# A change to a kernel

A Trainium2 kernel in Tile. Each change is traced through the code before it is run; then its result is given, and at the end why.

## The inputs

From the reference program:

~~~python
D_MODEL = 1024
BATCH = 1
SEQ = 1024
DEPTH = 2
CTX_LEN = 256
GRID_W = 64
N_MIXERS = 3
EPS = 1e-6
D_FF = 4 * D_MODEL
ATTN_HEADS = 8
ATTN_HD = D_MODEL // ATTN_HEADS // 2
ATTN_VD = 2 * ATTN_HD
QK_COLS = ATTN_HEADS * 2 * ATTN_HD
V_COLS = ATTN_HEADS * ATTN_VD
Q_BLOCK = 128
ROPE_BASE = 10000.0
S5_GROUP = 16
S5_GROUPS = D_MODEL // S5_GROUP
S5_STATE = 64
S5_CHUNK = 128
LRU_BW = 256
LRU_WIDTH = ((4 * D_MODEL // 3 + LRU_BW - 1) // LRU_BW) * LRU_BW
LRU_BLOCKS = LRU_WIDTH // LRU_BW
LRU_C = 8.0
CONV_W = 4
CONV_LEFT = 2
kernel_name = "hybrid_diffattn_s5_rglru_ctxprefix"
~~~

The reference program's inputs, by name, type and shape:

~~~text
x: float32 [1, 1024, 1024]
c: float32 [1, 1024]
ctx: float32 [1, 256, 1024]
c_ctx: float32 [1024]
ada_w: float32 [2, 1024, 6144]
ada_b: float32 [2, 6144]
norm_g: float32 [2, 4, 1024]
mlp_w1: float32 [2, 1024, 4096]
mlp_w2: float32 [2, 4096, 1024]
attn_w_qkv: float32 [1, 1024, 3072]
attn_w_o: float32 [1, 1024, 1024]
attn_lambda: float32 [1, 4, 64]
attn_subln: float32 [1, 128]
s5_a_re: float32 [1, 2, 64, 64]
s5_a_im: float32 [1, 2, 64, 64]
s5_b_re: float32 [1, 2, 64, 64, 16]
s5_b_im: float32 [1, 2, 64, 64, 16]
s5_c_re: float32 [1, 2, 64, 16, 64]
s5_c_im: float32 [1, 2, 64, 16, 64]
s5_log_dt: float32 [1, 2, 64]
s5_d: float32 [1, 1024]
s5_w_glu: float32 [1, 1024, 2048]
lru_w_in: float32 [0, 1024, 3072]
lru_conv_w: float32 [0, 4, 1536]
lru_conv_b: float32 [0, 1536]
lru_w_gate: float32 [0, 2, 2, 6, 256, 256]
lru_b_gate: float32 [0, 2, 2, 1536]
lru_a_param: float32 [0, 2, 1536]
lru_w_out: float32 [0, 1536, 1024]
~~~

## The kernel

This version passes the check below. Parts that the changes do not touch are left out, as marked.

~~~python
import numpy as np
import concourse.bass as bass
import concourse.tile as tile
from concourse import mybir
F32 = mybir.dt.float32
F32R = mybir.dt.float32r
I32 = mybir.dt.int32
AF = mybir.ActivationFunctionType
ALU = mybir.AluOpType
AX = mybir.AxisListType
KB = 256
EPS = 1e-6
# ... lines 13 to 52 left out
class Prog:
# ... lines 54 to 66 left out
    def fv(self, off, *dims):
        return self.view(self.F, off, dims)
    def rv(self, off, *dims):
        return self.view(self.R, off, dims)
    def hv(self, off, *dims):
        return self.view(self.H, off, dims)
    def wv(self, off, *dims):
        return self.view(self.W, off, dims)
# ... lines 75 to 87 left out
    def stages(self, fns, gap=None):
        at = max([self.epi_at] + [at + len(f) for at, f in self.epi]) if gap is None else self.epi_at
        self.epi.append((at, list(fns)))
        self.epi_at = at + (gap or 1)
    def advance(self, n=1000):
        while n and self.epi:
            i = min(range(len(self.epi)), key=lambda j: self.epi[j][0])
            at, fns = self.epi[i]
            self.note("epi")
            fns.pop(0)()
            self.epi[i] = (at + 1, fns)
            if not fns:
                self.epi.pop(i)
            n -= 1
    def mm3(self, out, ah, al, bh, bl, first, last):
# ... lines 103 to 105 left out
        mm(out, al, bh, start=False, stop=last)
# ... lines 107 to 123 left out
    def rms(self, src, junk, n=1024):
        nc = self.nc
        st = self.stat.next()
        nc.scalar.activation(junk, src, AF.Square, accum_out=st[:, 0:1])
# ... lines 128 to 130 left out
    def setup(self):
# ... lines 132 to 137 left out
        rows, rows2, rows3 = self.fv(0, 128), self.fv(0.5, 128)[0:96], self.fv(1, 128)[0:64]
# ... lines 139 to 147 left out
        self.dma(rows[0:8, :], I["c"].rearrange("o (k p) -> (o k) p", p=128))
        self.dma(rows[8:16, :], I["c_ctx"].rearrange("(k p) -> k p", p=128))
        b = self.misc.next()
        nc.tensor.transpose(b[:, 0:16], rows[0:16, :], self.ident[0:16, 0:16])
# ... lines 152 to 199 left out
    def ada_half(self, l, seg, half, acc):
        nc = self.nc
        self.note("ada")
        for kk in range(4):
            w = shaped(self.raw.next(), (2, 512))
            c0 = 1024 * seg + 512 * half
# ... lines 206 to 214 left out
        m = self.modc[:, l, seg, :, 4 * half : 4 * half + 4]
        nc.vector.tensor_tensor(m, acc[:, 0:128].rearrange("p (j r) -> p r j", j=4)[:, 0:2], m, ALU.add)
        if seg == 1:
            nc.vector.tensor_scalar(m, m, 1.0, None, ALU.add)
            nc.vector.tensor_tensor(m, m, bcast(self.ng[:, l, 0, 4 * half : 4 * half + 4], 1, 2), ALU.mult)
# ... lines 220 to 247 left out
    def hgroups(self):
        return [(self.hv(0, 8, 512), self.hv(16, 8, 512)),
                (self.hv(32, 8, 512), self.hv(48, 8, 512)),
                (self.hv(64, 8, 256), self.hv(72, 8, 256))]
    def to_feature(self, tiles, A, B, hi, lo, banks, tmps, k, eng=None):
# ... lines 253 to 255 left out
        for i, t in enumerate(tiles):
            nc.tensor.transpose(b[:, 128 * i : 128 * i + 128], t[:, 128 * k : 128 * k + 128], self.ident)
        t = tmps.next()[:, 0:n]
        nc.vector.tensor_scalar(t, b[:, 0:n], A[:, k : k + 1], B[:, k : k + 1], ALU.mult, ALU.add)
        self.split(hi[:, k, :], lo[:, k, :], t, eng or nc.gpsimd)
    PAIRS = ((0, 1), (2, 3), (4,))
    def v_norm(self, g):
        tiles = []
        self.note("xnorm")
        xs = [self.xs.next() for _ in self.PAIRS[g]]
        for pr, x in zip(self.PAIRS[g], xs):
            self.pair_dma((self.I["x"][0], self.I["ctx"][0]), pr, x)
        for x in xs:
            for sl in range(2):
                r = self.rms(x[:, sl], self.f0(4.5, 1024))
                self.nc.gpsimd.tensor_scalar(x[:, sl], x[:, sl], r, 1.0, ALU.mult, ALU.mult)
                tiles.append(x[:, sl])
        return tiles
    def phase_v(self):
        nc, I = self.nc, self.I
        self.xs = Ring([self.f0(8.5 + 8 * i, 2, 1024) for i in range(4)] + [self.fv(0, 2, 1024)])
        tmps = [Ring([v(o, 512), v(o + 2, 512)]) for v, o in ((self.fv, 0), (self.wv, 12), (self.wv, 12))]
        self.hT = self.hgroups()
        A, B = self.modc[:, 0, 1], self.modc[:, 0, 0]
# ... lines 280 to 296 left out
        def feature(g, k, eng=None):
            self.note("feat")
            m = 1 if g == 2 else 0
            self.to_feature(tiles[g], A[:, m], B[:, m], self.hT[g][0], self.hT[g][1], banks[g], tmps[g], k, eng)
# ... lines 301 to 313 left out
        for half in range(2):
            for seg in (1, 0):
                self.ada_half(0, seg, half, self.bank(5 if seg else 7))
            kk = range(2 * half, 2 * half + 2)
            weights(load(self.raw, 0, kk), kk, [nc.vector if half else nc.gpsimd] * 2)
        self.raw = Ring([self.wv(4 * i, 1024) for i in range(3)])
# ... lines 320 to 327 left out
        tiles.append(self.v_norm(1))
# ... lines 329 to 333 left out
        tiles.append(self.v_norm(2))
        raws = load(Ring([self.f0(32.5, 1024), self.f0(36.5, 1024)]), 1, (3, 2))
        tok = [(g, i) for g in range(3) for i in range(len(self.G_TILES[g]))]
        for nb in range(2):
            for n, (g, i) in enumerate(tok[4 * (1 - nb) :]):
# ... lines 339 to 361 left out
    def proj_weights(self, h, T):
# ... lines 363 to 366 left out
        def split(half):
            hi, lo = self.wr.next()
            self.split(hi, lo, raw[:, 4 * half : 4 * half + 4], self.nc.gpsimd)
# ... lines 370 to 439 left out
    def maxima(self, u, p, sm):
        ts = self.nc.vector.tensor_scalar
        if u == 0:
            for t in range(2):
                for c in range(2):
                    i = 512 * t + 256 * c
                    ts(p[c][:, 256 * t : 256 * t + 256], self.PS[:, i : i + 256], 1.0, None, ALU.mult, ALU.min,
                       accum_out=sm[:, 2 * t + c : 2 * t + c + 1])
        else:
            for c in range(2):
                ts(p[c], self.PS[:, 1280 * c : 1280 * c + 1280], 1.0, None, ALU.mult, ALU.min, accum_out=sm[:, c : c + 1])
    def exps(self, u, c, p, sm, s0, sn):
        nc = self.nc
        if u == 0:
            for t in range(2):
                x = p[c][:, 256 * t : 256 * t + 256]
                nc.scalar.activation(x, x, AF.Exp, bias=sm[:, 2 * t + c : 2 * t + c + 1], scale=-1.0,
                                     accum_out=(sn if c else s0)[:, t : t + 1])
        else:
            nc.scalar.activation(p[c], p[c], AF.Exp, bias=sm[:, c : c + 1], scale=-1.0,
                                 accum_out=sn[:, 0:1] if c else s0[:, u + 1 : u + 2])
# ... lines 461 to 498 left out
    def b_start(self):
        self.rq, self.rs, self.rc = self.fv(0, 512), self.fv(2, 512), self.fv(4, 512)
        self.cosT, self.sinT = self.wv(8, 1024), self.wv(12, 1024)
        self.raw = Ring([self.wv(0, 1024), self.wv(4, 1024)])
# ... lines 503 to 523 left out
    def phase_b(self):
# ... lines 525 to 530 left out
        self.raw = Ring([self.wv(0, 1024)])
# ... lines 532 to 553 left out
        def values(h, pair, n):
            V = loaded[h, "v"]
            last = 2 if pair == 0 else 10
            for kt in range(4 * n, min(4 * n + 4, last)):
                self.mm3(pb[:, 0:256], V[0][:, kt], V[1][:, kt], self.wT[0][:, kt], self.wT[1][:, kt],
                         kt == 0, kt == last - 1)
# ... lines 560 to 577 left out
        nob, nrb = self.wv(4, 256), self.wv(5, 256)
        nhi, nlo = self.wv(6, 256).bitcast(F32R), self.wv(7, 256).bitcast(F32R)
# ... lines 580 to 587 left out
        def norm_pair(h, pair):
            nc.vector.scalar_tensor_tensor(nob, nob, self.sg, nrb, ALU.mult, ALU.mult)
            self.split(nhi, nlo, nob, nc.gpsimd)
            for j, t in enumerate((nhi, nlo)):
                self.dma(self.on[h, j, :, 256 * pair : 256 * pair + 256], t.bitcast(F32))
        cols7 = ((2, 0), (0, 0), (0, 256), (1, 0), (1, 256))
        buf6 = [(nob, nrb), (self.wv(6, 256), self.wv(7, 256))]
# ... lines 595 to 623 left out
        wraw6 = [shaped(self.wv(x, 1024), (2, 512)) for x in (0, 8, 12)]
# ... lines 625 to 668 left out
        with self.manual():
            for n in range(72 + 5):
# ... lines 671 to 707 left out
                for f in todo7:
                    f.pop(0)()
                    if f:
                        run7.append(f)
# ... lines 712 to 754 left out
                if pv:
                    self.note("pairout")
                    pair_out(*pv)
                    sums.append((n + 1, lambda a=pv: pair_sums(*a)))
                    if pv[0] == 7 and pv[1] < 4:
                        tail.append((n + 1, pv[1]))
# ... lines 761 to 773 left out
                if front and u % 2 == 0:
                    todo.append((n + 2, h, pair))
# ... lines 776 to 790 left out
                if tail and tail[0][0] == n:
                    run7.append(list(norm7(tail.pop(0)[1])))
            run7.append(list(norm7(4)))
# ... lines 794 to 817 left out
    def s5_prep(self):
# ... lines 819 to 822 left out
        fv = self.f0
# ... lines 824 to 887 left out
        def to_cols(rows, T, c0, n):
            for i in range(0, n, 4):
                b = self.misc.next()
                m = min(4, n - i)
                for j in range(m):
                    nc.tensor.transpose(b[:, 128 * j : 128 * j + 128],
                                        rows[:, i + j].rearrange("p a b -> p (a b)"), self.ident)
# ... lines 895 to 920 left out
        half = lambda h: r1[:, :, h].rearrange("p c q -> p q c")
        tt(ta, br, crb, ALU.mult)
        tt(tb, bi, cib, ALU.mult)
        tt(half(0), ta, tb, ALU.subtract)
# ... lines 925 to 927 left out
        tt(half(1), ta, tb, ALU.add)
# ... lines 929 to 952 left out
        for j, p in enumerate((pr, pi)):
# ... lines 954 to 1012 left out
    def s5_toeplitz(self, o):
# ... lines 1014 to 1018 left out
        for q in range(4):
            k = self.fv(o + 0.25 + 2.25 * (q % 2), 2, 15, 16)
            f0 = self.fv(o + 4.75 + 0.25 * (q % 2), 2, 16)
            ys = slice(2 * q, 2 * q + 2)
            kk = k.rearrange("p y m c -> p y (m c)")
            self.dma(kk[:, :, 0:128], kv[1][:, ys])
            self.dma(kk[:, :, 128:240], kv[0][:, ys, 16:128])
            self.dma(f0, kv[0][:, ys, 0:16])
# ... lines 1027 to 1030 left out
            self.dma(self.ktd.rearrange("(y g) c n -> (g c) y n", g=8)[:, ys], kk)
# ... lines 1032 to 1037 left out
    def s5_phases(self, o):
        nc = self.nc
        g = nc.gpsimd.tensor_tensor
        B, P, P16 = (self.fv(x, *d).bitcast(I32) for x, d in ((o, (128, 16)), (o + 8, (128,)), (o + 8.5, (128,))))
# ... lines 1042 to 1052 left out
        fill(B, 16, P)
        g(P16, B[:, :, 8], B[:, :, 8], ALU.add)
        self.dma(self.ptd[:, 5 * KB : 13 * KB], B.rearrange("p a b -> p (a b)"))
        yield
        A = self.fv(o, 128, 10).bitcast(I32)
        fill(A, 10, P16)
        self.dma(self.ptd[:, 0 : 5 * KB], A.rearrange("p a b -> p (a b)"))
        yield
    def phase_c(self):
# ... lines 1062 to 1064 left out
        G = [self.fv(44, 1024), self.fv(48, 1024)]
        for m in range(2):
            self.row_bc(G[m], 0, 2, m)
        xs = Ring([self.wv(0, 1024), self.wv(4, 1024), self.fv(52, 1024)])
        self.raw = Ring([self.wv(8, 1024), self.wv(12, 1024)])
# ... lines 1070 to 1072 left out
        A, B = self.modc[:, 0, 4], self.modc[:, 0, 3]
# ... lines 1074 to 1076 left out
        def finish(g, i, y):
            m = 1 if g == 2 else 0
            x, r = xs.next(), [None, None]
            a, b = t[i][:, 0:512], t[i][:, 512:1024]
            def s0():
                self.tile_dma(x0, i, x)
                st = self.stat.next()
                nc.scalar.activation(b, y, AF.Square, accum_out=st[:, 1:2])
                nc.scalar.activation(b, a, AF.Square, accum_out=st[:, 0:1])
# ... lines 1086 to 1089 left out
            def s1():
                nc.vector.scalar_tensor_tensor(b, y, r[0], G[m][:, 512:1024], ALU.mult, ALU.mult)
                nc.vector.scalar_tensor_tensor(a, a, r[0], G[m][:, 0:512], ALU.mult, ALU.mult)
# ... lines 1093 to 1098 left out
            self.stages((s0, s1, s2, s3), 2)
        def feature(g, k):
            m = 1 if g == 2 else 0
            return lambda: self.to_feature([t[i] for i in self.G_TILES[g]], A[:, m], B[:, m], self.hT[g][0],
# ... lines 1103 to 1105 left out
        for nb in range(2):
# ... lines 1107 to 1115 left out
            for g in order:
# ... lines 1117 to 1128 left out
                if nb:
                    self.stages([feature(g, k) for k in range(8)])
        self.advance()
    def mlp(self, l, hT, hid, hid4, wr, yacc, tmps, plan, nbg, last, done):
# ... lines 1133 to 1147 left out
            self.split(h, lo, r, eng)
            return h, lo
        def up(hid, g, w, c):
            n = 128 * len(tiles[g])
            self.note(f"up{g}")
            b = mb.next()[:, 0:n]
            for k in range(8):
                self.mm3(b, w[0][:, k], w[1][:, k], hT[g][0][:, k], hT[g][1][:, k], k == 0, k == 7)
            def square():
                self.note("sq")
                t = tmps.next()[:, 0:n]
                nc.scalar.activation(t, b, AF.Relu)
                nc.vector.tensor_tensor(t, t, t, ALU.mult)
                self.split(hid[0][:, c : c + n], hid[1][:, c : c + n], t)
            return square
        def down(hid, i, c, w, first):
            y = yb.next()
            self.note(f"down{i}")
            tk = slice(c, c + 128)
            for nb in range(2):
                n = slice(512 * nb, 512 * nb + 512)
                for j, h in enumerate(hid):
                    self.mm3(y[:, n], h[0][:, tk], h[1][:, tk], w[j][0][:, n], w[j][1][:, n], j == 0, j == len(hid) - 1)
            if first:
                return lambda: nc.vector.tensor_copy(yacc[i], y)
            return lambda: nc.vector.tensor_tensor(yacc[i], y, yacc[i], ALU.add)
        for f, groups in plan:
            if f == 0 and groups == (1,):
                self.advance()
            wu = [load1(2 * f + j) for j in range(2)]
            wd = [load2(2 * f + j) for j in range(2)]
            for j in range(2):
                for g in groups:
                    up(hid[j], g, wu[j], 128 * tiles[g][0])()
                    self.advance(2)
                self.step(nbg)
            for g in groups:
                for i in tiles[g]:
                    down(hid, i, 128 * i, wd, f == 0)()
                    self.advance(2)
        if l == 0:
            self.drain()
            self.raw = Ring([self.fv(x, 1024) for x in (44, 48, 52)])
        for gs in last:
            wu = [load1(28 + j) for j in range(4)]
            for g in gs:
                for j in range(4):
                    up(hid4[g][j], g, wu[j], 0)()
                    self.advance(2)
            wd = [load2(28 + j) for j in range(4)]
            if l == 0 and 1 in gs:
                raws = [self.raw.next() for _ in range(3)]
                for k in range(3):
                    self.ada_load(raws[k], 1, 2, k)
            for g in sorted(gs):
                for i in tiles[g]:
                    down(hid4[g], i, 128 * (i - tiles[g][0]), wd, False)()
                    done(i)
                    self.advance(2)
        if l == 0:
            for k in range(8):
                self.note("ada")
                self.ada_product(raws[k % 3], k, self.bank(7))
                if k < 5:
                    self.ada_load(raws[k % 3], 1, 2, k + 3)
        self.advance()
    def mlp0(self):
        self.last = []
        hid = [(self.rv(10 * j, 1280), self.rv(5 + 10 * j, 1280)) for j in range(2)]
        wr = Ring([(self.rv(20 + 8 * i, 1024), self.rv(24 + 8 * i, 1024)) for i in range(4)])
        self.yacc = [self.fv(4 * i, 1024) for i in range(10)]
        tmps = Ring([self.fv(40, 512), self.fv(42, 512)])
        self.raw = Ring([self.wv(4 * (i ^ 2), 1024) for i in range(4)])
        acc = self.bank(3)
        self.bg += [self.ada(0, 5, acc), self.rows_out(0, acc)] + [self.ada(1, seg, acc) for seg in (0, 1, 3)] + [self.rows_out(1, acc), self.s5_matrices(44, acc),
                                                                  self.s5_toeplitz(44), self.s5_phases(44)]
        plan = [(0, (2, 0)), (1, (2, 0)), (0, (1,)), (1, (1,))] + [(f, (2, 0, 1)) for f in range(2, 14)]
        hid4 = [[(self.rv(4 * j, 512), self.rv(4 * j + 2, 512)) for j in range(4)]] * 2
        hid4.append([(v(x, 256), v(x + 1, 256)) for v, x in ((self.rv, 16), (self.rv, 18), (self.hv, 28), (self.hv, 30))])
        self.mlp(0, self.hT, hid, hid4, wr, self.yacc, tmps, plan, 6, ((0,), (2, 1)), self.mlp0_done)
# ... lines 1228 to 1241 stand in the diff
        return self.hv({7: 32, 8: 64, 9: 68}.get(i, 4 * i), 1024).bitcast(F32)
    def m0_pair(self, i, junk):
        nc = self.nc
        v, pool = nc.vector, nc.gpsimd
        G, A, B = self.m0rows
# ... lines 1247 to 1257 stand in the diff
            self.rsqrt_guess(r, var, tmp)
# ... lines 1259 to 1274 stand in the diff
        G, A, B = self.m0rows
        y, x, junk = self.yacc[i], self.m0x(i), self.PS[:, 1536:2048]
        st = self.tl.next()
        ms, half, var, r, tmp = (st[:, j : j + 1] for j in range(5))
        def squares(row):
            def run():
                for h in range(2):
                    nc.scalar.activation(junk, y[:, 512 * h : 512 * h + 512], AF.Square, accum_out=half if h else ms)
                pool.tensor_tensor(w, y, row, ALU.mult)
            return run
        def guess():
            v.tensor_tensor(ms, ms, half, ALU.add)
            v.tensor_scalar(var, ms, 1.0 / 1024, EPS, ALU.mult, ALU.add)
            self.rsqrt_guess(r, var, tmp)
        def residual():
            self.rsqrt_newton(r, var, tmp)
            v.scalar_tensor_tensor(y, w, r, x, ALU.mult, ALU.add)
        def modulate():
            self.rsqrt_newton(r, var, tmp)
            v.scalar_tensor_tensor(y, w, r, B, ALU.mult, ALU.add)
        return [squares(G), guess, residual, squares(A), guess, modulate]
    def rms2(self, src):
        nc = self.nc
        st = self.stat.next()
        for h in range(2):
            nc.scalar.activation(self.bank(3), src[:, 512 * h : 512 * h + 512], AF.Square, accum_out=st[:, h : h + 1])
        nc.vector.tensor_tensor(st[:, 0:1], st[:, 0:1], st[:, 1:2], ALU.add)
        nc.vector.tensor_scalar(st[:, 1:2], st[:, 0:1], 1.0 / 1024, EPS, ALU.mult, ALU.add)
        self.rsqrt(st[:, 2:3], st[:, 1:2], st[:, 3:4])
        return st[:, 2:3]
    def s5(self):
        nc = self.nc
        v, act, pool, mm = nc.vector, nc.scalar, nc.gpsimd, nc.tensor.matmul
        U = shaped(self.U[:, 0 : 64 * 192], (64, 192))
        ggs = [self.view(self.U, 48, (8, 8, 16)), self.fv(38, 8, 8, 16)]
        u = self.fv(36, 4, 8, 16)
        r8 = self.r8
        At, Bt = self.fv(42.5, 128, 10).bitcast(I32), self.fv(47.5, 128, 16).bitcast(I32)
        A0, B0 = self.hv(36, 2, 4, 10).bitcast(I32), self.hv(37, 2, 4, 16).bitcast(I32)
        phs = [(self.fv(x, 4, 160), self.fv(x + 2.5, 4, 160)) for x in (0, 24.5, 7.5)]
        ts = [[(self.fv(x, 4, 160), self.fv((29.5, 20)[d], 4, 160)) for x in ((5, 12.5), (15, 17.5))[d]] for d in range(2)]
        cs = [[(self.fv(x, 4, 128), self.fv(y, 4, 128)) for x, y in (((5, 32), (12.5, 34)), ((15, 22.5), (17.5, 22.5)))[d]]
              for d in range(2)]
        slots = []
        for b in (self.hv(64, 4096).bitcast(F32), self.wv(0, 4096)):
            slots.append((shaped(b[:, 0:1536], (2, 4, 192)), shaped(b[:, 1536:2560], (2, 4, 128)),
                          shaped(b[:, 2560:3072], (4, 128)), shaped(b[:, 3072:4096], (2, 4, 128)), b))
        gT = self.gT = self.hgroups()[0:2]
        raws4 = [self.view(self.U, 4 * k, (1024,)) for k in range(8)]
        raws5 = [self.fv(x, 1024) for x in (43, 47, 51, 8, 0)] + [self.view(self.U, 32 + 4 * k, (1024,)) for k in range(3)]
        def load_x(n):
            self.dma(slots[n % 2][4][:, 0:1536], self.recd[n, :, 0:1536])
        def load_w(n):
            b = slots[n % 2][4]
            self.dma(b[:, 1536:3072], self.recd[n, :, 1536:3072])
            for h in range(2):
                self.dma(b[64 * h : 64 * h + 64, 3072:4096], self.recd[n, 64 - 64 * h : 128 - 64 * h, 1536:2560])
        def transposed(pr, q):
            y = self.fv(8 * pr, 2, 1024).rearrange("p s (g c) -> p g s c", c=16)[:, 16 * q : 16 * q + 16]
            c0 = 0 if pr == 4 else 32 + 32 * pr
            v.transpose(U[:, 16 * q : 16 * q + 16, c0 : c0 + 32], y)
        def phase(n, d):
            x0, P = 64 * d + 4 * n, phs[(2 * n + d) % 3][0].bitcast(I32)
            a, b = (At[:, x0 : x0 + 4], Bt[:, x0 : x0 + 4]) if n else (A0[:, d], B0[:, d])
            pool.tensor_tensor(P.rearrange("p x (a b) -> p x a b", b=16), bcast(a, 3, 16), bcast(b, 2, 10), ALU.add)
        def trig(n, d):
            Ps, Pc = phs[(2 * n + d) % 3]
            act.activation(Pc, Ps.bitcast(I32), AF.Sin, scale=0.5 * UNPHASE)
            act.activation(Ps, Ps.bitcast(I32), AF.Sin, scale=UNPHASE)
            act.activation(Pc, Pc, AF.Square)
            act.activation(Pc, Pc, AF.Copy, scale=-2.0, bias=1.0)
        def xbank(n, d, j):
            b = 1024 * ((4 * n + 2 * d + j) % 3)
            return self.PS[:, b : b + 1024]
        def inputs(n, d):
            X = slots[n % 2][0]
            cols = slice(0, 160) if d == 0 else slice(32, 192)
            for j in range(2):
                b = xbank(n, d, j)
                for i in range(4):
                    o = 512 * (i // 2) + 160 * (i % 2)
                    mm(b[:, o : o + 160], X[:, d, i, 64 * j : 64 * j + 128], U[:, 4 * n + i, cols], start=True, stop=True)
        def rotate(n, d):
            (Ps, Pc), (t1, t2) = phs[(2 * n + d) % 3], ts[d][n % 2]
            for j, (t, P) in enumerate(((t1, Pc), (t2, Ps))):
                b = xbank(n, d, j)
                x = bass.AP(b.tensor, b.offset + (159 if d else 0),
                            [list(b.ap[0]), [512, 2], [160, 2], [-1 if d else 1, 160]])
                four = lambda a: a.rearrange("p (a b) n -> p a b n", b=2)
                v.tensor_tensor(four(t), x, four(P), ALU.mult)
        def scan(n, d):
            t1, t2 = ts[d][n % 2]
            x0 = 64 * d + 4 * n
            for i in range(4):
                v.tensor_tensor_scan(t2[:, i], r8[:, x0 + i : x0 + i + 1].to_broadcast([128, 160]), t1[:, i], 0.0,
                                     ALU.mult, ALU.add)
        def back(eng, n, d, j):
            Ps, Pc = phs[(2 * n + d) % 3]
            o = cs[d][n % 2][j]
            if d:
                o = bass.AP(o.tensor, o.offset + 127, [list(o.ap[0]), [128, 4], [-1, 128]])
            h = slice(31, 159)
            eng.tensor_tensor(o, ts[d][n % 2][1][:, :, h], (Ps if j else Pc)[:, :, h], ALU.mult)
        def outputs(n):
            X, W1, T, W2, _ = slots[n % 2]
            for i in range(4):
                o = self.bank(6 + n % 2)[:, 128 * i : 128 * i + 128]
                mm(o, U[:, 4 * n + i, 32:160], T[:, i], start=True, stop=False)
                for d in range(2):
                    for j, W in enumerate((W1, W2)):
                        mm(o, cs[d][n % 2][j][:, i], W[:, d, i], start=False, stop=d == 1 and j == 1)
        def tr(kb, g, b):
            for i in range(4):
                nc.tensor.transpose(b[:, 128 * i : 128 * i + 128], ggs[kb % 2][:, 4 * g + i].rearrange("p g c -> p (g c)"), self.ident)
        def tr_out(kb, g, b):
            hi, lo = gT[g][0][:, kb], gT[g][1][:, kb]
            act.activation(hi, b, AF.Copy, scale=0.5)
# ... lines 1392 to 1413 stand in the diff
            act.activation(U[:, 0:16, 160:192], U[:, 0:16, 0:32], AF.Copy)
            phase(0, 0)
            phase(0, 1)
            trig(0, 0)
            load_x(1)
            load_w(1)
            for n in range(19):
                run, m = n < 16, n - 2
                gelu = 0 <= m < 16
                bank, other = self.bank(6 + n % 2), self.bank(7 - n % 2)
                y = shaped(bank, (4, 8, 16))
                lo = tr_out((n - 4) // 2, n % 2, other) if n >= 4 else None
                if 1 <= n <= 16:
                    back(pool, n - 1, 1, 1)
                if gelu:
                    act.activation(u, y, AF.Square, scale=float(np.sqrt(0.044715)))
                if run:
                    trig(n, 1)
                    inputs(n, 0)
                if 0 < n < 15:
                    phase(n + 1, 0)
                if run:
                    rotate(n, 0)
                if lo:
                    lo()
                if gelu:
                    v.scalar_tensor_tensor(u, u, 1.0, y, ALU.add, ALU.mult)
                    act.activation(u, u, AF.Tanh, scale=float(np.sqrt(2.0 / np.pi)))
                if run:
                    inputs(n, 1)
                    t1, t2 = ts[0][n % 2]
                    pool.tensor_tensor(t1, t1, t2, ALU.add)
                if gelu:
                    pool.tensor_scalar(u, u, 1.0, 1.0, ALU.mult, ALU.add)
                if 0 < n < 15:
                    trig(n + 1, 0)
                if run:
                    scan(n, 0)
                    if n == 0:
                        fill((4, 1), (4, 2), (4, 3))
                        act.activation(U[:, 16:64, 160:192], U[:, 16:64, 0:32], AF.Copy)
                        phase(1, 0)
                        trig(1, 0)
                    rotate(n, 1)
                if gelu:
                    gv = ggs[m // 2 % 2].rearrange("p t g c -> p g t c")
                    v.tensor_tensor(gv[:, 4 * (m % 2) : 4 * (m % 2) + 4], u, y, ALU.mult)
                if run:
                    back(v, n, 0, 0)
                    back(pool, n, 0, 1)
                    t1, t2 = ts[1][n % 2]
                    v.tensor_tensor(t1, t1, t2, ALU.add)
                    scan(n, 1)
                    back(v, n, 1, 0)
                if n == 0:
                    v.tensor_copy(self.adat, self.bank(7)[:, 0:256])
                if n == 16:
                    self.ada_cols(1, 2, self.bank(5))
                    for k, w in enumerate(raws4):
                        self.ada_product(w, k, self.bank(3))
                if 1 <= n <= 16:
                    outputs(n - 1)
                if n + 1 < 16:
                    phase(n + 1, 1)
                if 3 <= n < 19:
                    tr((n - 3) // 2, 1 - n % 2, bank)
                if n == 13:
                    for k, w in enumerate(raws4):
                        self.ada_load(w, 1, 4, k)
                if n == 15:
                    for k, w in enumerate(raws5):
                        self.ada_load(w, 1, 5, k)
                if n == 17:
                    self.ada_end(1, 4, self.bank(3))
                    for k, w in enumerate(raws5):
                        self.ada_product(w, k, self.bank(5))
                if n + 2 < 16:
                    load_x(n + 2)
                if 1 <= n and n + 1 < 16:
                    load_w(n + 1)
            tr_out(7, 1, bank)()
            self.ada_end(1, 5, self.bank(5))
    def glu(self):
# ... lines 1497 to 1499 left out
        G = self.fv(32, 1024)
        for _ in self.rows_out(1, self.bank(3)):
            pass
        self.row_bc(G, 1, 2, 0)
# ... lines 1504 to 1506 left out
        self.raw = Ring([self.wv(4 * i, 1024) for i in range(4)])
        self.hT = self.gT
        spare = [self.hv(64 + 4 * i, 1024).bitcast(F32) for i in range(4)]
        halves = [shaped(self.hv(64 + 8 * i, 2048).bitcast(F32), (2, 1024))[:, :, 512:1024] for i in range(2)]
        self.act_set("natural_log_exp_and_others")
        for g in range(2):
# ... lines 1513 to 1533 left out
            if g == 0:
                self.glu_done(0, y1, G, spare, tmps, Ring([self.bank(6), self.bank(7)]))
        self.advance()
        self.glu_done(1, y1, G, [self.fv(36, 1024), self.wv(0, 1024)] + halves, tmps, Ring([self.bank(3)]))
    def glu_done(self, g, y1, G, xs, tmps, tb):
        nc = self.nc
        A, B = self.modc[:, 1, 4, 0], self.modc[:, 1, 3, 0]
        def finish(t, x):
# ... lines 1542 to 1547 left out
            def s1():
                nc.vector.scalar_tensor_tensor(y, y, r[0], G, ALU.mult, ALU.mult)
# ... lines 1550 to 1555 left out
            self.stages((s0, s1, s2, s3), 1)
        tiles = range(4 * g, 4 * g + 4)
        for t, x in zip(tiles, xs):
            finish(t, x)
        self.stages([lambda k=k: self.to_feature([y1[t] for t in tiles], A, B, self.hT[g][0], self.hT[g][1], tb, tmps, k)
                     for k in range(8)])
    def mlp1(self):
        self.raw = Ring([self.wv(4 * i, 1024) for i in range(1, 4)])
        hid = [(self.hv(64 + 8 * j, 1024), self.hv(68 + 8 * j, 1024)) for j in range(2)]
# ... lines 1565 to 1567 left out
        self.xs = Ring([self.fv(32, 1024), self.fv(36, 1024)])
        plan = [(0, (0,)), (1, (0,)), (0, (1,)), (1, (1,))] + [(f, (0, 1)) for f in range(2, 14)]
        hid4 = [[(self.hv(64 + 4 * j, 512), self.hv(66 + 4 * j, 512)) for j in range(4)]] * 2
        self.mlp(1, self.hT, hid, hid4, wr, self.yacc, tmps, plan, 0, ((0,), (1,)), self.mlp1_done)
    def mlp1_done(self, t):
        nc = self.nc
        G, y = self.wv(0, 1024), self.yacc[t]
        if t == 0:
            self.row_bc(G, 1, 5, 0)
        x = self.xs.next()
        self.dma(x, self.xc[t])
        r = self.rms2(y)
        nc.vector.scalar_tensor_tensor(y, y, r, G, ALU.mult, ALU.mult)
        nc.gpsimd.tensor_tensor(y, x, y, ALU.add)
        self.dma(self.out[0].rearrange("(c t) d -> t c d", t=8)[t], y)
    def run(self):
        tc = self.tc
        pool = lambda name, **kw: tc.tile_pool(name=name, bufs=1, **kw)
        with pool("cst") as self.cst, pool("psp", space=bass.MemoryType.PSUM) as psp, \
# ... lines 1587 to 1603 left out
            self.raw = Ring([self.wv(4 * i, 1024) for i in range(4)])
            self.misc = Ring([self.bank(i) for i in range(6, 8)])
            with pool("r0") as rp, pool("fc") as cp:
                self.R, self.F = rp.tile([128, 59 * KB], F32R, name="R0"), cp.tile([128, 8 * KB], F32, name="FC")
                with pool("f0") as fp:
# ... lines 1609 to 1613 left out
                    self.raw = Ring([self.wv(4 * i, 1024) for i in range(4)] + [self.f0(24.5 + 4 * i, 1024) for i in range(4)])
                    self.mark("V")
                    self.phase_v()
                self.mark("B")
# ... lines 1618 to 1623 left out
                if self.stop == "B":
                    return
            with pool("f2") as fp:
                self.F = fp.tile([128, 56 * KB], F32, name="F2")
                with pool("r2") as rp:
                    self.R = rp.tile([128, 52 * KB], F32R, name="R2")
                    self.raw = Ring([self.wv(4 * i, 1024) for i in range(4)])
# ... lines 1631 to 1654 left out
            with pool("r4") as rp, pool("f4") as fp:
# ... lines 1656 to 1659 left out
                if self.stop == "G":
# ... lines 1661 to 1678 left out
def kernel(**inputs):
# ... lines 1680 to 1688 left out
    with tile.TileContext(nc, **TILE_KW) as tc:
        Prog(tc, aps, out).run()
    r = _run(nc, [arrays], core_ids=[0])
    return r.results[0]["out_x"]
~~~

## The check

Each version is built for the chip and then run in the instruction-level simulator with its race detector on. The run must end, and the outputs must be finite and agree with the reference within bounds. A version can fail by a data race, a semaphore race, a deadlock, NaN or inf, wrong values, a read of memory that it has not written, or a refusal by the build. The simulator fills memory that was never written with NaN and refuses most reads of bytes that still belong to an earlier tile. Tile gives a tile its slot at its first write; tiles of one tag take their slots in the order in which the code first writes them, while other ready work may be reordered; a deadlock over slots is found when the kernel is built.

## Change 1, to the kernel above

~~~diff
--- before.py
+++ after.py
@@ -1228,14 +1228,16 @@
     def mlp0_done(self, i):
         if i in (0, 8):
             m = i // 8
-            rows = ((self.wv(12, 1024), self.hv(72, 1024).bitcast(F32), self.hv(76, 1024).bitcast(F32)) if m else
-                    (self.wv(0, 1024), self.wv(4, 1024), self.wv(8, 1024)))
+            rows = ([self.hv(x, 1024).bitcast(F32) for x in (40, 72, 76)] if m else
+                    [self.wv(x, 1024) for x in (0, 4, 8)])
             for t, (l, seg) in zip(rows, ((0, 5), (1, 1), (1, 0))):
                 self.row_bc(t, l, seg, m)
             self.m0rows = rows
         self.tile_dma(self.xa, i, self.m0x(i))
         if i > 7:
-            self.last.append(self.m0_last(i, self.fv(40, 1024) if i == 9 else self.wv(0, 1024)))
+            fns = self.m0_last(i, self.fv(40, 1024) if i == 9 else self.wv(12, 1024))
+            self.stages(fns[0:3], 1)
+            self.last.append(fns[3:])
         elif i % 2:
             self.stages(self.m0_pair(i - 1, self.PS[:, 1536:2048]), 2)
     def m0x(self, i):
@@ -1247,11 +1249,14 @@
         ys, xs = [self.yacc[i], self.yacc[i + 1]], [self.m0x(i), self.m0x(i + 1)]
         st = self.tl.next()
         ms, half, var, r, tmp = (st[:, 2 * j : 2 * j + 2] for j in range(5))
-        def squares():
-            for j, y in enumerate(ys):
-                for h in range(2):
-                    nc.scalar.activation(junk, y[:, 512 * h : 512 * h + 512], AF.Square,
-                                         accum_out=(half if h else ms)[:, j : j + 1])
+        def squares(row):
+            def run():
+                for j, y in enumerate(ys):
+                    for h in range(2):
+                        nc.scalar.activation(junk, y[:, 512 * h : 512 * h + 512], AF.Square,
+                                             accum_out=(half if h else ms)[:, j : j + 1])
+                    pool.tensor_tensor(y, y, row, ALU.mult)
+            return run
         def guess():
             v.tensor_tensor(ms, ms, half, ALU.add)
             v.tensor_scalar(var, ms, 1.0 / 1024, EPS, ALU.mult, ALU.add)
@@ -1259,16 +1264,13 @@
         def residual():
             self.rsqrt_newton(r, var, tmp)
             for j, y in enumerate(ys):
-                v.scalar_tensor_tensor(y, y, r[:, j : j + 1], G, ALU.mult, ALU.mult)
-                pool.tensor_tensor(y, xs[j], y, ALU.add)
-            for j, y in enumerate(ys):
+                v.scalar_tensor_tensor(y, y, r[:, j : j + 1], xs[j], ALU.mult, ALU.add)
                 self.tile_dma(self.xb, i + j, y, store=True)
         def modulate():
             self.rsqrt_newton(r, var, tmp)
             for j, y in enumerate(ys):
-                v.scalar_tensor_tensor(y, y, r[:, j : j + 1], A, ALU.mult, ALU.mult)
-                (v if j else pool).tensor_tensor(y, y, B, ALU.add)
-        return [squares, guess, residual, squares, guess, modulate]
+                v.scalar_tensor_tensor(y, y, r[:, j : j + 1], B, ALU.mult, ALU.add)
+        return [squares(G), guess, residual, squares(A), guess, modulate]
     def m0_last(self, i, w):
         nc = self.nc
         v, pool = nc.vector, nc.gpsimd
@@ -1392,22 +1394,20 @@
             return lambda: v.scalar_tensor_tensor(lo, b, 0.5, hi.bitcast(F32), ALU.mult, ALU.subtract)
         for t, c0, w in ((A0, 0, 10), (B0, 5 * KB, 16)):
             self.dma(t, self.ptd[:, c0 : c0 + 128 * w].rearrange("p (d x w) -> p d x w", d=2, w=w)[:, :, 0:4])
-        load_x(0)
-        load_w(0)
         def fill(*todo):
             for a in todo:
                 transposed(*a)
-        s6, s7 = self.last
-        for f in s6[0:3] + s7[0:1] + s6[3:4] + s7[1:2]:
-            f()
+        s8, s9 = self.last
+        load_x(0)
         fill(*((0, q) for q in range(4)))
         fill((1, 0), (2, 0), (3, 0))
-        for f in s7[2:3] + s6[4:6] + s7[3:4]:
+        for f in s8 + s9[0:1]:
             f()
         fill(*((pr, q) for pr in (3, 1, 2) for q in range(1, 4)))
         with self.manual():
-            s7[4]()
-            s7[5]()
+            for f in s9[1:]:
+                f()
+            load_w(0)
             transposed(4, 0)
             self.dma(self.fv(42.5, 13 * KB).bitcast(I32), self.ptd)
             self.act_set("silu_and_others")
~~~

### Trace

**Step 1. The diff in order.**
- `mlp0_done`: the m=1 rows become `hv(40)`, `hv(72)`, `hv(76)`, where G was in `wv(12)`. The scratch `w` of tile 8 goes from `wv(0)` to `wv(12)`. The first three functions of `m0_last` join `self.stages(..., 1)`, and `self.last` keeps `fns[3:]`.
- `m0_pair`: `squares` takes a row and multiplies `y` by it on GpSimd in place. `residual` and `modulate` become one `scalar_tensor_tensor` per tile.
- `s5`: `load_x(0)` comes before the rest of tiles 8 and 9. `load_w(0)` moves into `manual()` behind `s9[1:]`. The lists are re-sliced.

**Step 2. Who owns `hv(40)` at `done(8)`?**
A unit is 256 elements, so `hv(40, 1024)` is units 40..44. `hgroups` puts group 1 high at 32..48. The groups appear to be tiles 0-3, 4-7 and 8-9: `PAIRS` has two, two and one pairs, and `hid4[2]` is 256 wide. `G_TILES` itself is left out.

In the last pass `gs` is (2, 1). Both groups run `up` before any `down`, so units 32..80 have had their last `hT` read when `done(4)` begins. `sorted(gs)` gives tiles 4..7, then 8 and 9.

At `done(8)` the live H units are:
- `m0x(6)` at 24..28, and `m0x(7)` at 32..36;
- `hid4[2]`'s `hv(28)` and `hv(30)` at 28..32;
- `m0x(8)` and `m0x(9)` at 64..72.

Rows at 40..44, 72..76 and 76..80 meet none of them. Tile orders the row DMA after the earlier `up` reads of the same bytes.

**Step 3. Does `wv(12)` still hold anything for tile 8?**
Before the `last` loop `mlp` runs `self.drain()` and sets `self.raw` to `fv` 44, 48 and 52. The weight ring therefore leaves W.

The m=0 rows take `wv` 0..12. Pair 6 is queued at `done(7)` and may still be reading them while tile 8 starts. The new scratch is 12..16, disjoint from them. The m=1 rows no longer touch W, so there is no overwrite of a row in use.

Tile 9's `fv(40)` covers 40..44, which are the two `tmps` buffers. They are used only in `square`, and every `up` has finished by then. The `ada_load` buffers begin at 44.

**Step 4. Captured rows and the stage order.**
Pairs are made at `done(1)`, `done(3)`, `done(5)` and `done(7)`, and each binds `G, A, B = self.m0rows` when called. `done(8)` rebinds the attribute only afterwards, so pair 6 keeps its m=0 rows. Tiles 8 and 9 bind the m=1 rows.

Take `epi_at` as e at `done(1)`. The pairs start at e, e+2, e+4 and e+6, tile 8 at e+8 and tile 9 at e+9. `advance` always picks the lowest `at`, and each list runs front first, so no list is run out of order. The final `self.advance()` in `mlp` has n=1000 and empties them all. `residual` for 8 and 9 has thus been issued before `s5`.

Slices: `fns[0:3]` is squares(G), guess, residual. `fns[3:]` is squares(A), guess, modulate. `s8 + s9[0:1]` is all three of tile 8 and squares of 9. `s9[1:]` is guess and modulate. All twelve functions run once, in order.

**Step 5. The pair arithmetic.**
First pass: `ms` and `half` are sums over the unscaled `y`, because the two Square activations are coded before `pool.tensor_tensor(y, y, row, ALU.mult)`. They run on different engines. Tile records the write after the read on `y`, so the multiply waits.

`residual` gives y·G·r + x, equal to the removed form. `tile_dma(..., store=True)` reads `y`. squares(A) then takes the sums, and GpSimd writes y·A only after the store, again a tracked dependency. `modulate` gives y·A·r + B. The stored value is the residual without A, as before.

Is the row multiply shared across `h`? It stands outside the `h` loop and inside the `j` loop, so it runs once per tile.

Legality: GpSimd operands are `fv`, `wv` or `hv`, all SBUF; the Trainium skill's PSUM page forbids it only PSUM. `scalar_tensor_tensor(y, y, r, xs[j], mult, add)` has two full-partition SBUF tensors and a [128,1] scalar. All start at the same partition, so no quadrant mismatch arises. The junk in bank 3 is fp32 and written by ScalarE.

**Step 6. Does `load_x(0)` destroy an input of the tail?**
Slot 0 is `hv(64, 4096)`, and `b[:, 0:1536]` is units 64..70. That covers `m0x(8)` and half of `m0x(9)`. Their only reader is `residual`, which by Step 4 was issued during `mlp`. The remaining functions read `y`, `w`, A at 72..76 and B at 76..80. None lies in 64..70. The staging closes this.

**Step 7. Does `load_w(0)` destroy A or B?**
Its pieces are columns 1536..4096, units 70..80, over both rows. It follows `s9[1:]`, whose `modulate` is the last reader of B; the last reader of A is squares(A) in `s9[0:1]`, earlier still.

Does `manual()` keep dependencies? Its body is left out. The next DMA, `self.fv(42.5, 13 * KB)`, overlaps tile 9's `w` at 40..44, so both versions need an order after `modulate` there. The loop inside also reloads slots without explicit waits. No printed line adds semaphores or drops tracking, so Tile orders the write after the read.

The first uses of these bytes are `outputs(0)` at n=1, reading T, W1 and W2, long after in the code. `inputs(0, 0)` reads only X from `load_x(0)`. At n=1, `load_w(2)` reuses the slot after `outputs(0)`, unchanged. No wait points backwards: `modulate` depends on no later DMA.

**Step 8. The remaining places in `s5`.**
`transposed(pr, q)` for pr 0..3 reads `yacc` 0..7, all modulated in the staged lists. Pair 4 is `fv(32..40)`, tiles 8 and 9, first read by `transposed(4, 0)` after `s9[1:]`. `A0` and `B0` sit at `hv` 36..37.5, outside the new row at 40..44.

`gT` group 1 covers 40..44, but `tr_out` writes it from n=4. The G row there is dead after `residual`. Slot 1 over `wv(0..16)` is first written by `load_x(1)` and `load_w(1)`, coded after tile 8's last use of `wv(12)`.

Bank 3: tiles 8 and 9 use it during `mlp` as the pairs already do, while `ada_product` there uses bank 7. The matmul bank rings are left out. Tile serialises same-bank accesses of two engines within a tensor.

The `tl` statistics ring is advanced once per `m0_pair` or `m0_last` call, six times in all, as before; its depth is left out. Lifetimes of tiles 8 and 9 are no longer than they were.

**Step 9. Weighing.**
No traced place leads to a fault. The riskiest moved access is `load_w(0)` over rows A and B, closed by its position after `for f in s9[1:]`. Next is `load_x(0)` over `m0x(8)`, closed by `self.stages(fns[0:3], 1)` with the final `self.advance()`. What remains open is the unseen body of `manual()`. The forecast is that the version passes.

Verdict before the run: it passes the check (chance of passing: 88 in 100).

### Result

The version passed the check.

## Why change 1 passed

A near version produced NaN or inf:

~~~text
NonfiniteError: dt.float32@PS_66_set+256:[[4096, 128], [1, 256]]_acted has 5352 nonfinite elements, 16.3330078125%
~~~

From that version to this one:

~~~diff
--- before.py
+++ after.py
@@ -1408,4 +1408,5 @@
             for f in s9[1:]:
                 f()
+            load_w(0)
             transposed(4, 0)
             self.dma(self.fv(42.5, 13 * KB).bitcast(I32), self.ptd)
~~~

The easiest place to break is the moved `load_w(0)`. The change deletes it from beside `load_x(0)`, because its destination, columns 1536 to 4096 of slot 0 (H units 70 to 80), holds, as it did before the change, rows A (72 to 76) and B (76 to 80) for tiles 8 and 9. It must come after the last read of B, in `modulate` of `s9[1:]`, and before `outputs(0)`, coded at n = 1, reads T, W1 and W2. The line `load_w(0)` after `for f in s9[1:]` meets both; the code decides this.

The near version lacks exactly that line. Nothing else fills block 0's weights: the code before the loop calls only `load_w(1)`, and the loop's first call is `load_w(2)`, after `outputs(0)`. Block 0 is then multiplied by leftovers: half of `m0x(9)`, A and B. Those bytes were written and are very likely finite, so no unwritten-memory NaN need arise. The message names a 256-column piece of `PS` at column 256, in bank 0, while `outputs` writes banks 6 and 7. Likely the wrong values overflow in a later activation; the lines there are left out, and the message does not name the instruction.

`load_x(0)` can come early because `self.stages(fns[0:3], 1)` runs `residual`, the only reader of `m0x(8)` and `m0x(9)`, inside `mlp`.

The trace in hindsight. The forecast was right. Step 7 decided it: it placed `load_w(0)` after the last reader of B and ahead of `outputs(0)`; Steps 4 and 6 closed the early `load_x(0)`.

Step 8 is false where it says of units 40..44 "`tr_out` writes it from n=4". At n = 4 the group is `n % 2` = 0; group 1 starts at n = 5, and its high units 40 to 44 belong to kb 4 and 5, so first at n = 13. The conclusion survives.

Step 7 rested on the left-out body of `manual()`, Step 2 on the left-out `G_TILES`, Step 8 on the unseen depth of `tl` and the bank rings. The pass settles these doubts for the simulated run only; the chip was not run.

To carry over. When a load into a reused slot is moved past the last readers of the slot's old contents, check both ends: that it follows those readers, and that it still exists before the first read of the new data.
